# A change to a kernel

A Trainium2 kernel in raw Bass. Each change is traced through the code before it is run; then its result is given, and at the end why.

## The inputs

From the reference program:

~~~python
D_MODEL = 1024
BATCH = 1
SEQ = 512
DEPTH = 2
LRU_WIDTH = D_MODEL
LRU_BLOCKS = 8
LRU_BLOCK_W = LRU_WIDTH // LRU_BLOCKS
CONV_W = 4
LRU_C = 8.0
MLA_HEADS = 8
QK_NOPE = 128
QK_ROPE = 64
QK_HEAD = QK_NOPE + QK_ROPE
V_HEAD = D_MODEL // MLA_HEADS
Q_RANK = 256
KV_RANK = 128
ROPE_THETA = 10000.0
Q_BLOCK = 128
D_FF = -(-8 * D_MODEL // (3 * 256)) * 256
EPS = 1e-6
D_IN = LRU_WIDTH + Q_RANK + KV_RANK + QK_ROPE + 2 * D_MODEL
IN_SPLIT_POINTS = (LRU_WIDTH,
                   LRU_WIDTH + Q_RANK,
                   LRU_WIDTH + Q_RANK + KV_RANK,
                   LRU_WIDTH + Q_RANK + KV_RANK + QK_ROPE,
                   LRU_WIDTH + Q_RANK + KV_RANK + QK_ROPE + D_MODEL)
DEPTH_2 = 1
D_MIX = D_MODEL
MLSTM_WIDTH = D_MIX // 2
MLSTM_HEADS = 4
MLSTM_HEAD_DIM = MLSTM_WIDTH // MLSTM_HEADS
MLSTM_CHUNK = 64
CONV_WIDTH = 4
POOL_WIDTH = D_MIX - MLSTM_WIDTH
POOL_WINDOWS = (2, 4, 8, 16)
POOL_GROUPS = len(POOL_WINDOWS)
N_EXPERTS = 32
TOP_K = 4
def setup_inputs(seed=0):
    out = dict(first_inputs(seed))
    for name, value in second_inputs(seed + 1).items():
        if name != "x":
            out[name + "_2"] = value
    return out
def setup_inputs(seed=0):
    import zlib
    import numpy as np
    out = dict(_drawn_inputs(seed))
    spreads = {}
    factors = {'lru_ba': 8.0,
     'lru_bx': 4.388,
     'q_norm_g': 8.0,
     'kv_norm_g': 5.631,
     'ig_b_2': 64.0,
     'b_gate_2': 8.0,
     'b_up_2': 24.771,
     'b_down_2': 8.0,
     'head_norm_g_2': 2.855}
    for name, (base, spread) in spreads.items():
        noise = np.random.default_rng([zlib.crc32(name.encode()), seed]).standard_normal(out[name].shape)
        drawn = base * np.exp(spread * noise) if base else spread * noise
        out[name] = __import__('jax').numpy.asarray(drawn.astype(out[name].dtype))
    for name, factor in factors.items():
        out[name] = (out[name] * factor).astype(out[name].dtype)
    return out
~~~

## The kernel

This version passes the check below. Parts that the changes do not touch are left out, as marked.

~~~python
from contextlib import ExitStack
import numpy as np
import concourse.bass as bass
from concourse import mybir
F32 = mybir.dt.float32
F32R = mybir.dt.float32r
BF16 = mybir.dt.bfloat16
I32 = mybir.dt.int32
U32 = mybir.dt.uint32
ACT = mybir.ActivationFunctionType
ALU = mybir.AluOpType
AX = mybir.AxisListType
P = 128
D = 1024
S = 512
KD = D // P
NT = S // P
DEPTH = 2
HEADS = 8
NOPE, ROPE = 128, 64
QR, KVR = 256, 128
DFF = 2816
NF = DFF // P // 2
C_Q = D
C_KV = D + QR
C_KR = C_KV + KVR
C_GA = C_KR + ROPE
C_GB = C_GA + D
# ... lines 29 to 35 stand in the diff
K_MASK, K_TRI, K_LT = 390, 518, 646
K_INV, K_I32, K_I48 = 774, 790, 822
K_I64 = 892
NK = 1020
RAW_SLOTS, W_SLOTS = 4, 3
ADA_CHUNKS = 6 * D // 256
SLOT = 2048
class Signals:
    def __init__(self, nc, ctx, names, at, tag=""):
        self.sem = {n: ctx.enter_context(nc.semaphore(n + tag)) for n in names.split()}
        self.count = {n: 0 for n in self.sem}
        self.at, self.known = at, dict(at)
    def inc(self, name, number=None, also=(), n=1):
        self.count[name] += n
        for key in [(name, number), *also]:
            self.at[key] = (name, self.count[name])
        return self.sem[name], n
    def event(self, name, number=None):
        sem, value = self.known[name, number] if self.known else (next(iter(self.sem)), 1)
        return self.sem[sem], value
    def last(self, name):
        return self.sem[name], self.count[name]
# ... lines 58 to 66 left out
    for half in range(2):
# ... lines 68 to 80 left out
        self.sg, self.l, self.chunks, self.prev, self.used, self.hi = sg, l, chunks, prev, used, hi
# ... lines 82 to 129 left out
def column_sums(pe, out, sq, one, first, last):
    for t in range(NT):
        ins = pe.matmul(out[:, t:t + 1], sq[:, t * P:(t + 1) * P], one[:, 0:1], start=first and t == 0, stop=last, skip_group_check=True)
    return ins
def spread(pe, out, cols, ident):
    for t in range(NT):
        ins = pe.matmul(out[:, t * P:(t + 1) * P], cols[:, t:t + 1].broadcast_to([P, P]), ident, start=True, stop=True)
    return ins
def log1p(v, sg, sem, out, u, s, p):
    v.tensor_scalar(s, u, 2.0, None, ALU.add).then_inc(*sg.inc(sem))
    v.wait_ge(*sg.last(sem))
    v.reciprocal(s, s).then_inc(*sg.inc(sem))
# ... lines 142 to 151 left out
        v.tensor_scalar(out, out, 1.0 / n, None, ALU.add).then_inc(*sg.inc(sem))
        v.wait_ge(*sg.last(sem))
    v.scalar_tensor_tensor(out, out, 2.0, s, ALU.mult, ALU.mult).then_inc(*sg.inc(sem))
# ... lines 155 to 161 stand in the diff
        sp.wait_ge(*L.prev.sg.event("vec_used"))
    sp.dma_start(m["vec"][:], W["vecs"][l]).then_inc(*sg.inc("vec_in", n=16))
# ... lines 164 to 169 left out
    for n, (kind, i, _) in enumerate(L.chunks):
# ... lines 171 to 173 left out
        if n == 4:
            if L.prev:
                sp.wait_ge(*L.prev.sg.event("acc", FIRST_GROUP["fo", 2 * KD - 1]))
# ... lines 177 to 194 left out
        elif kind == "uq":
            parts = []
            for k in range(2):
                dst = raw[:, k * 1024:(k + 1) * 1024].rearrange("p (h n) -> p h n", h=4)
                src = w_uq[:, k, 4 * i:4 * i + 4, :]
# ... lines 200 to 209 left out
        else:
            half, j = divmod(i, KD)
            parts = [(raw[:, 0:NF * P].rearrange("p (k n) -> p k n", k=NF),
                      w_fo[:, half * NF:(half + 1) * NF, j * P:(j + 1) * P])]
        for dst, src in parts:
            sp.dma_start(dst, src).then_inc(*sg.inc(f"raw_in{slot}", also=[("raw", n)], n=16))
# ... lines 216 to 220 left out
SCALE = (NOPE + ROPE) ** -0.5
def layer_act(act, L, after, start, m, b):
    K, X, HH, sg = m["K"], m["X"], m["HH"], L.sg
    fed = [AHEAD if L.prev else 0]
# ... lines 225 to 227 left out
            fed[0] += 1
    def square(t, k):
# ... lines 230 to 235 stand in the diff
        elif L.prev:
            act.wait_ge(*L.prev.sg.event("stat", 2))
        else:
            act.wait_ge(*start.event("st_stat", KD - 1))
        out, sums = (m["rc"], b[4][:, 0:NT]) if t or L.prev else (m["rstd"], b[4][:])
        act.activation(out[:], sums, ACT.Sqrt, bias=K[:, eps:eps + 1], scale=1.0 / D).then_inc(*sg.inc("act_root", t))
        scale, shift = (8, 0) if t == 0 else (32, 24)
        act.wait_ge(*sg.event("ada_out", t))
        for k in range(KD):
            if t == 0 and not L.prev and k in (0, 4):
                feed(k // 4)
            act.wait_ge(*sg.event("dve_h", ("n", t, k)))
            if k >= 2:
                act.wait_ge(*sg.event("hl", (t, k - 2)))
            h = dict(scale=m["mod"][:, scale + k:scale + k + 1], bias=m["mod"][:, shift + k:shift + k + 1])
            act.activation(m["nh"][:, k % 2, :], m["nt"][:, k % 2, :], ACT.Identity, **h)
            act.activation(HH[:, k, :], m["nt"][:, k % 2, :], ACT.Identity, **h).then_inc(*sg.inc("act_hi", ("h", t, k)))
    norm(0, K_E6)
    act.wait_ge(*sg.event("absa"))
    act.activation(m["sm"][:, 8:16], m["sm"][:, 0:8], ACT.Exp, scale=-1.0).then_inc(*sg.inc("act_out", "expa"))
# ... lines 256 to 333 left out
    for h in range(-2, HEADS):
        if 0 <= h + 1 < HEADS:
            for q in Q_ORDER:
# ... lines 337 to 340 left out
                act.activation(m["P2"][:, (h + 1) % 2, P_AT[q]:P_AT[q] + w], score_bank(b, q), ACT.Exp,
                                       bias=m["nm"][:, n % 8:n % 8 + 1], scale=SCALE,
# ... lines 343 to 370 left out
    for q in range(2 * NF):
        half, j = divmod(q, NF)
# ... lines 373 to 392 left out
def layer_dve(v, L, after, start, m, b):
    f = lambda t: t.bitcast(F32)
    K, X, HH, HL, vec, mod, sg = m["K"], m["X"], m["HH"], m["HL"], m["vec"], m["mod"], L.sg
# ... lines 396 to 429 left out
    def norm(t):
        v.wait_ge(*sg.event("act_root", t))
        if t or L.prev:
            root = b[4]
            v.reciprocal(m["rc"][:], m["rc"][:]).then_inc(*sg.inc("dve_out", ("rc", t), also=[("rc", t)]))
            v.wait_ge(*sg.event("spread", t))
        else:
            root = m["rstd"]
# ... lines 438 to 448 left out
                v.tensor_tensor(HL[:, k - 1, :], m["nh"][:, (k - 1) % 2, :], f(HH)[:, k - 1, :],
                                ALU.subtract).then_inc(*sg.inc("dve_lo", ("h", t, k - 1), also=[("hl", (t, k - 1))]))
# ... lines 451 to 458 left out
    sm, hb = m["sm"], m["hb"]
# ... lines 460 to 553 left out
    for h in range(-2, HEADS):
        if 0 <= h + 1 < HEADS:
            for q in Q_ORDER:
                n = 4 * (h + 1) + q
                one = lambda t: m[t][:, n % 8:n % 8 + 1]
# ... lines 559 to 561 left out
                v.tensor_reduce(one("mx"), score_bank(b, q), AX.X, ALU.max).then_inc(*sg.inc("step_dve"))
                v.wait_ge(*sg.last("step_dve"))
                v.tensor_scalar(one("nm"), one("mx"), -SCALE, None, ALU.mult).then_inc(*sg.inc("dve_max", n, also=[("max", n)] + [("max", n - 2)] * (q == 2)))
        if h + 2 < HEADS:
# ... lines 566 to 569 left out
            v.tensor_tensor(m["qa"][:, a % 2, :], b[4][:], m["T"][:], ALU.mult).then_inc(*sg.inc("dve_qa", a, also=[("qa", a)]))
        if 0 <= h + 1 < HEADS:
            for q in Q_ORDER:
                n, w = 4 * (h + 1) + q, (q + 1) * P
                one = lambda t: m[t][:, n % 8:n % 8 + 1]
                v.wait_ge(*sg.event("act_exp", n))
                v.reciprocal(one("rec"), one("sum")).then_inc(*sg.inc("step_dve"))
                v.wait_ge(*sg.last("step_dve"))
                pp = m["P2"][:, (h + 1) % 2, P_AT[q]:P_AT[q] + w]
                v.tensor_scalar(pp, pp, one("rec"), None, ALU.mult).then_inc(*sg.inc("dve_p", n, also=[("p", n)]))
        if h >= 0:
            for kb in (2, 3):
# ... lines 582 to 585 left out
                v.tensor_copy(m["PT"][:, T_AT[kb]:T_AT[kb] + w], b[5 + kb % 2][:, 0:w]).then_inc(*sg.inc("dve_pt", (h, kb), also=[("pt", (h, kb))]))
# ... lines 587 to 589 left out
                feed(W_INDEX["out", h - 6])
            v.wait_ge(*sg.event("o", h))
            v.scalar_tensor_tensor(m["to"][:], m["tgb"][:, h, :], 1.0, b[7][:], ALU.add, ALU.mult).then_inc(*sg.inc("step_dve"))
# ... lines 593 to 598 stand in the diff
            k = (i * count + j) % KD
            v.wait_ge(*sg.event("acc", g + j))
            v.scalar_tensor_tensor(X[:, k, :], b[(g + j) % 4][:], mod[:, gain + k:gain + k + 1], X[:, k, :],
                                           ALU.mult, ALU.add).then_inc(*sg.inc("dve_free", g + j, also=[("free", g + j), *also]))
# ... lines 603 to 608 stand in the diff
    norm(1)
    for q in range(2 * NF):
        half, j = divmod(q, NF)
# ... lines 612 to 623 left out
        v.tensor_tensor(m["hidl"][:, j, :], fh, f(m["hidh"])[:, j, :], ALU.subtract).then_inc(*sg.inc("dve_lo", ("ff", q), also=[("ffl", q)]))
        if j == NF - 1:
            if half == 0 and not L.prev:
                v.wait_ge(*sg.event("ada_col", 15))
                modulate(b[7], 40, 48, ("vec_used", None))
            for jj in range(KD):
                feed(W_INDEX["fo", half * KD + jj] + 2)
                if half:
                    v.wait_ge(*sg.event("dve_free", FIRST_GROUP["fo", jj]))
                if half and jj == KD - 1:
# ... lines 634 to 639 stand in the diff
    one = K[:, K_ONE:K_ONE + P]
    def bank(g):
        if g >= 4:
            pe.wait_ge(*sg.event("free", g - 4))
        elif L.prev:
            pe.wait_ge(*L.prev.sg.event("free", GROUPS + g - 4))
        return b[g % 4]
# ... lines 647 to 657 stand in the diff
    def ada_columns(kind, i):
        r = L.ada_after.get((kind, i))
        if r is None:
            return
        which, chunk = L.ada[r]
# ... lines 663 to 665 left out
        for j in range(2):
            c = 2 * chunk + j
            ins = pe.matmul(b[7 if which == "own" else 6][:, c:c + 1], m["acc"][:, r % 2, j * P:(j + 1) * P], one[:, 0:1], start=True, stop=True)
        ins.then_inc(*sg.inc("pe_step", also=[("ada_col", r)]))
    def dense(kind, i, xh=HH, xl=HL, norm=None):
        n, g = W_INDEX[kind, i], FIRST_GROUP[kind, i]
        hi, lo = weights(n)
        for j in range(2):
            out = bank(g + j)
            for k in range(KD):
                c = k * 256 + j * P
                if norm is not None and j == 0:
                    pe.wait_ge(*sg.event("hl", (norm, k)))
                ins = split3(pe, out[:], hi[:, c:c + P], lo[:, c:c + P], xh[:, k, :], xl[:, k, :], k == 0, k == KD - 1)
            ins.then_inc(*sg.inc("pe_step", also=[("acc", g + j), *([("w_used", n)] if j else [])]))
# ... lines 681 to 716 left out
        ins = split3(pe, out[:], m["ckvh"][:, tok], m["ckvl"][:, tok], ukv_hi[:, c:c + 512], ukv_lo[:, c:c + 512], True, True)
# ... lines 718 to 723 left out
    for h in range(-2, HEADS):
# ... lines 725 to 737 left out
        if h + 2 < HEADS:
# ... lines 739 to 751 left out
            ins.then_inc(*sg.inc("pe_step", also=[("qr_acc", a)]))
# ... lines 753 to 755 left out
            ins.then_inc(*sg.inc("pe_step", also=[("kn_acc", a), *([("w_used", W_INDEX["uq", 0])] if a == 3 else []), *([("w_used", W_INDEX["uq", 1]), ("w_used", W_INDEX["ukv", 0])] if a == 7 else [])]))
        if h >= 0:
            for kb in range(4):
# ... lines 759 to 763 left out
                for q in range(kb, 4):
                    pe.wait_ge(*sg.event("p", 4 * h + q))
                    c = P_AT[q] + kb * P
                    ins = pe.transpose(b[5 + kb % 2][:, (q - kb) * P:(q - kb + 1) * P], m["P2"][:, h % 2, c:c + P], K[:, K_ID:K_ID + P])
                ins.then_inc(*sg.inc("pe_step", also=[("t", (h, kb))]))
# ... lines 769 to 774 left out
                                start=(kb == 0), stop=(kb == 3))
            ins.then_inc(*sg.inc("pe_step", also=[("o", h)]))
# ... lines 777 to 785 stand in the diff
            dense("fi", half * NF + j, norm=None if half or j else 1)
        for j in range(KD):
            i = half * KD + j
# ... lines 789 to 791 left out
            pe.wait_ge(*sg.event("ffl", half * NF + NF - 1))
            for k in range(NF):
                c = k * P
# ... lines 795 to 803 stand in the diff
    K = m["K"]
    if who == "sp":
        engine.dma_start(K[:], W["consts"][:, 0:K_KEPT]).then_inc(*sg.inc("st_k", n=16))
        engine.dma_start(m["mask0"][:], W["consts"][:, K_MASK:K_MASK + P]).then_inc(*sg.inc("st_k", n=16))
# ... lines 808 to 814 left out
    if who == "dve":
# ... lines 816 to 819 left out
        v.tensor_copy(m["idb"][:], K[:, K_ID:K_ID + P])
# ... lines 821 to 841 left out
        for t in range(0, 8):
            engine.wait_ge(*sg.event("st_xt", t))
            dst = m["X"][:, t, :]
# ... lines 845 to 897 left out
def tensors(nc, ctx):
    m = {}
    def at(name, kib, shape, dtype=F32):
        m[name] = nc.alloc_sbuf_tensor_at(name, [shape[0], *shape[1:]], dtype, offset=BASE + int(kib * KB))
# ... lines 902 to 939 left out
    at("fth", 172, [P, 2, S])
    at("fh", 176, [P, 2, S])
# ... lines 942 to 947 stand in the diff
    at("ang", 180, [P, S])
    at("rot", 182, [P, S])
# ... lines 950 to 955 left out
    o = up(int(202.125 * KB) + K_KEPT * 4)
    mix_tensors(at, o)
# ... lines 958 to 966 stand in the diff
BASE = 16512
def program(nc, W, at):
    with ExitStack() as ctx:
# ... lines 970 to 973 left out
        for l in range(DEPTH):
            sg = Signals(nc, ctx, LAYER_SIGNALS, at.setdefault(f"layer{l}", {}), f"_{l}")
            layers.append(Part(sg, l, layer_chunks(l), layers[-1] if l else None, "raw_used", "w_hi"))
        mix = Signals(nc, ctx, MIX_SIGNALS, at.setdefault("mix", {}))
        mixed = Part(mix, DEPTH, [(*c, True) for c in MIX_CHUNKS], layers[-1], "mix_used", "mix_hi")
# ... lines 979 to 982 left out
        W = dict(W, h2tok=nc.dram_tensor("h2_by_token", (S, D), F32).ap(),
                 ybuf=nc.dram_tensor("expert_results", ((MAXB + 1) * BLK, D), F32).ap(),
# ... lines 985 to 995 left out
        def blocks(eng, who):
            eng.wait_ge(*route.event("bei"))
            return eng.value_load(m["bei"][0:1, NB:NB + 1], min_val=1, max_val=MAXB)
        def zero_results(pool, first, count):
            with pool.Fori(0, count) as i:
                rows = W["ybuf"][bass.ds((first + i) * BLK, BLK), :].rearrange("t (h n d) -> (t h) n d", h=2, d=P)
                zero = m["zero"][:].rearrange("p (o d) -> p o d", o=1).broadcast_to([P, NT, P])
# ... lines 1003 to 1043 left out
def constants():
    K = np.zeros((P, NK), np.float32)
    i = np.arange(P)
    K[:, K_ID:K_ID + P] = np.eye(P)
# ... lines 1048 to 1050 left out
    half = ROPE // 2
    K[:, K_INVF] = (np.float64(10000.0) ** (-(np.arange(half) * 2) / ROPE)).astype(np.float32)[i % half]
    K[:, K_SG] = np.where((i >= 64) & (i < 96), -1.0, 1.0)
    K[:, K_PH] = np.where(i < 64, np.pi / 2, 0.0)
    K[:, K_TRI:K_TRI + P] = i[None, :] >= i[:, None]
# ... lines 1056 to 1060 left out
    K[:, K_E6], K[:, K_E5] = 1e-6, 1e-5
    return K
def columns(v):
# ... lines 1064 to 1070 stand in the diff
    for at, name in ((V2_FIN, "final_norm_g"), (V2_N1, "norm1_g_2"), (V2_CW, "conv_w_2"), (V2_HN, "head_norm_g_2"),
                     (V2_PS, "pool_scale_2"), (V2_N2, "norm2_g_2")):
        c = columns(i[name])
        v[:, at:at + c.shape[1]] = c
# ... lines 1075 to 1078 left out
    v[:, V2_PM] = p % EXPERTS
# ... lines 1080 to 1085 left out
EXPERTS, TOP = 32, 4
BLK = 64
MAXB = S * TOP // BLK + EXPERTS
MIN_BLOCKS = S * TOP // BLK
V2_FIN, V2_N1, V2_CW, V2_HN, V2_PS, V2_N2, V2_IG, V2_FG, V2_TOK, V2_PM, V2_HALF = 0, 8, 16, 48, 52, 56, 64, 65, 66, 70, 71
NV2 = 72
# ... lines 1092 to 1094 left out
BESIDE_AT = {x: n for n, x in enumerate(sum(BESIDE, []))}
# ... lines 1096 to 1098 left out
def mix_groups():
    first, g = {}, 0
    for c in MIX_CHUNKS:
        first[c] = g
# ... lines 1103 to 1109 stand in the diff
    f = lambda t: t.bitcast(F32)
    K, X, HH, HL, vec = m["K"], m["X"], m["HH"], m["HL"], m["vec2"]
    one = K[:, K_ONE:K_ONE + P]
    CC = len(MIX_CHUNKS)
    if who == "sp":
        sp = engine
        w_in, w_out = [W[n][0].rearrange("(k p) n -> p k n", p=P) for n in ("w_in_2", "w_out_2")]
# ... lines 1117 to 1123 stand in the diff
                sp.wait_ge(*sg.event("pre", 7))
                sp.dma_start(m["pw"][:], W["pool_w_2"][0].rearrange("g c d -> c g d")).then_inc(*sg.inc("mix_small", "pw", n=16))
                sp.dma_start(m["wr"][:], W["w_router_2"][0].rearrange("(k p) e -> p k e", p=P)).then_inc(*sg.inc("mix_router", n=16))
                sp.dma_start(m["brow"][:], W["b_router_2"].broadcast_to([P, EXPERTS])).then_inc(*sg.inc("mix_router", also=[("router", None)], n=16))
            for e in L.raw_free(n):
                sp.wait_ge(*e)
            src = w_out[:, :, i * 256:(i + 1) * 256] if kind == "out" else \
                w_in[:, :, MIX_COLUMN[kind] + i * 256:MIX_COLUMN[kind] + i * 256 + 256]
            sp.dma_start(m["RAW"][:, L.raw(n), :].rearrange("p (k n) -> p k n", k=KD), src).then_inc(*sg.inc(f"mix_raw{L.raw(n)}", also=[("raw", n)], n=16))
        return
    if who == "pool":
        pool = engine
        pool.wait_ge(*sg.event("hl", KD - 1))
        for i, name in enumerate(("b_gate_2", "b_up_2", "b_down_2")):
            pool.dma_start(m["bf"][:, i, :], W[name][0].rearrange("e (q n) -> (e q) n", q=4)).then_inc(*sg.inc("mix_bias", also=[("bias", None)], n=16))
        pool.wait_ge(*sg.event("bias"))
        for j in range(3):
# ... lines 1141 to 1144 left out
            if j < 2:
                pool.tensor_tensor(m["bf"][:], m["bf"][:], m["bt"][:, j], ALU.subtract).then_inc(*sg.inc("mix_split", also=[("rest", j)]))
# ... lines 1147 to 1149 left out
    if who == "act":
        act = engine
        fed = [AHEAD]
        def feed(upto):
# ... lines 1154 to 1171 stand in the diff
        tanh_n = 0
        for n, (kind, i) in enumerate(MIX_CHUNKS):
            feed(n + 2)
            g = MIX_FIRST[kind, i]
            if kind == "qk":
                for j in range(2):
# ... lines 1178 to 1180 left out
                    act.activation(m["xpad"][:, j, 3:3 + S], b[(g + j) % 4][:], ACT.Copy).then_inc(*sg.inc("mix_free_act", also=[("free", g + j)]))
                for j in range(2):
# ... lines 1183 to 1185 left out
                    act.activation(m["stm"][:, j, :], m["qk"][:, 2 * i + j, :], ACT.Tanh, scale=0.5).then_inc(*sg.inc("mix_out_act", also=[("qkt", 2 * i + j)]))
            elif kind == "v":
                for j in range(4):
                    act.wait_ge(*sg.event("acc", g + j))
                    act.activation(m["v2"][:, j, 2 * i:2 * i + 2, 0:MD], b[(g + j) % 4][:, 0:256].rearrange("p (h c) -> p h c", h=2), ACT.Copy).then_inc(*sg.inc("mix_free_act", also=[("free", g + j)]))
                if i == 0:
                    act.wait_ge(*sg.event("row_abs"))
                    act.activation(m["row"][0:4, 2, :], m["row"][0:4, 1, :], ACT.Exp, scale=-1.0).then_inc(*sg.inc("mix_out_act", also=[("row_exp", None)]))
                else:
                    act.wait_ge(*sg.event("row_m"))
                    act.activation(m["row"][0:4, 2, :], m["row"][0:4, 1, :], ACT.Exp, scale=-1.0).then_inc(*sg.inc("mix_out_act", also=[("row_em", None)]))
# ... lines 1197 to 1236 left out
        act.activation(m["rs16"][:], m["vv"][:], ACT.Sqrt, bias=K[:, K_E5:K_E5 + 1]).then_inc(*sg.inc("mix_out_act", also=[("rs_root", None)]))
        act.wait_ge(*sg.event("rs"))
        for h in range(MH):
# ... lines 1240 to 1242 left out
            ins.then_inc(*sg.inc("mix_out_act", also=[("hn_act", h)]))
        for h in range(MH):
            act.wait_ge(*sg.event("ym", h))
            act.activation(HH[:, h, :], m["hm"][:, h, :], ACT.Copy).then_inc(*sg.inc("mix_out_act", also=[("ymh", h)]))
        def square(k):
            act.wait_ge(*sg.event("x2", k))
            if k >= 2:
                act.wait_ge(*sg.event("rsq_used", k - 2))
            act.activation(m["sq"][:, k % 2, :], X[:, k, :], ACT.Square).then_inc(*sg.inc("mix_out_act", also=[("rsq", k)]))
# ... lines 1252 to 1258 left out
    if who == "dve":
        v = engine
        fed = [AHEAD]
        def feed(upto):
# ... lines 1263 to 1292 stand in the diff
            g = MIX_FIRST[kind, i]
            if kind == "gate":
                v.wait_ge(*sg.event("acc", g))
                v.tensor_scalar(row(0), b[g % 4][0:4, :], vec[0:4, V2_IG:V2_IG + 1], None, ALU.add).then_inc(*sg.inc("mix_free_dve", also=[("free", g)]))
                v.wait_ge(*sg.event("acc", g + 1))
                v.tensor_scalar(row(5), b[(g + 1) % 4][0:4, :], vec[0:4, V2_FG:V2_FG + 1], None, ALU.add).then_inc(*sg.inc("mix_free_dve", also=[("free", g + 1)]))
                v.wait_ge(*sg.event("free", g + 1))
                v.tensor_scalar(row(3), row(5), -1.0, None, ALU.mult).then_inc(*sg.inc("mix_dve"))
                v.wait_ge(*sg.last("mix_dve"))
                v.tensor_tensor(row(1), row(5), row(3), ALU.max).then_inc(*sg.inc("mix_out_dve", also=[("row_abs", None)]))
            elif kind == "qk":
                for j in range(2):
                    blk = 2 * i + j
                    pre, pad = m["qk"][:, blk, :], m["xpad"][:, j, :]
                    cw = lambda t: vec[:, V2_CW + 8 * t + blk:V2_CW + 8 * t + blk + 1]
                    v.wait_ge(*sg.event("free", g + j))
                    v.tensor_scalar(pre, pad[:, 0:S], cw(0), None, ALU.mult).then_inc(*sg.inc("mix_dve"))
                    v.wait_ge(*sg.last("mix_dve"))
                    v.scalar_tensor_tensor(pre, pad[:, 1:1 + S], cw(1), pre, ALU.mult, ALU.add).then_inc(*sg.inc("mix_dve"))
                    v.wait_ge(*sg.last("mix_dve"))
                    v.scalar_tensor_tensor(pre, pad[:, 2:2 + S], cw(2), pre, ALU.mult, ALU.add).then_inc(*sg.inc("mix_dve"))
                    v.wait_ge(*sg.last("mix_dve"))
                    v.scalar_tensor_tensor(pre, pad[:, 3:3 + S], cw(3), pre, ALU.mult, ALU.add).then_inc(*sg.inc("mix_out_dve", also=[("pre", blk)]))
                for j in range(2):
                    blk = 2 * i + j
                    v.wait_ge(*sg.event("qkt", blk))
                    v.scalar_tensor_tensor(m["qk"][:, blk, :], m["stm"][:, j, :], 1.0, m["qk"][:, blk, :], ALU.add, ALU.mult).then_inc(*sg.inc("mix_out_dve", also=[("qk_done", blk)]))
# ... lines 1320 to 1322 left out
                v.tensor_scalar(row(3), row(3), 0.0, None, ALU.max).then_inc(*sg.inc("mix_dve"))
                v.wait_ge(*sg.last("mix_dve"))
                v.tensor_tensor(row(3), row(3), row(1), ALU.add).then_inc(*sg.inc("mix_dve"))
                v.wait_ge(*sg.last("mix_dve"))
                v.tensor_scalar(row(3), row(3), -1.0, None, ALU.mult).then_inc(*sg.inc("mix_dve"))
# ... lines 1328 to 1330 left out
                v.tensor_tensor_scan(row(4), row(6), row(3), 0.0, ALU.mult, ALU.add).then_inc(*sg.inc("mix_dve"))
                v.wait_ge(*sg.last("mix_dve"))
                v.tensor_tensor(row(0), row(0), row(4), ALU.subtract).then_inc(*sg.inc("mix_dve"))
                v.wait_ge(*sg.last("mix_dve"))
                v.tensor_tensor_scan(row(5), row(0), row(0), 0.0, ALU.max, ALU.max).then_inc(*sg.inc("mix_dve"))
                v.wait_ge(*sg.last("mix_dve"))
                v.tensor_tensor(row(1), row(4), row(5), ALU.add).then_inc(*sg.inc("mix_out_dve", also=[("row_m", None)]))
# ... lines 1338 to 1348 left out
                v.tensor_copy(m["gcol"][:], b[5][:, 0:32]).then_inc(*sg.inc("mix_out_dve", also=[("gcol", None)]))
# ... lines 1350 to 1358 left out
        def pooled(gi):
            v.wait_ge(*sg.event("emptied", ("u", gi)))
            u = src = m["upad"][:, gi % 2, :]
            for d in range(gi + 1):
                to = m["spad"][:, d % 2, :]
                v.tensor_tensor(to[:, 16:16 + S], src[:, 16:16 + S], src[:, 16 - (1 << d):16 - (1 << d) + S], ALU.add).then_inc(*sg.inc("mix_dve"))
                v.wait_ge(*sg.last("mix_dve"))
                src = to
# ... lines 1367 to 1371 left out
            v.tensor_tensor(pl[:, 0:w], src[:, 16:16 + w], m["inv"][:, 0:w], ALU.mult).then_inc(*sg.inc("mix_dve"))
            v.wait_ge(*sg.last("mix_dve"))
            v.tensor_tensor(pl[:, 0:w], pl[:, 0:w], u[:, 16:16 + w], ALU.subtract).then_inc(*sg.inc("mix_out_dve", also=[("pooled", gi)]))
# ... lines 1375 to 1380 left out
                v.tensor_tensor(m["dnc"][:, two], den, m["gcol"][:, 16 + 8 * half + h:16 + 8 * half + h + 5:4], ALU.max).then_inc(*sg.inc("mix_dve"))
# ... lines 1382 to 1388 left out
                ins = v.scalar_tensor_tensor(m["dnc"][:, two], den, -1.0, m["dnc"][:, two], ALU.mult, ALU.max)
# ... lines 1390 to 1399 left out
            v.tensor_tensor(m["vv"][:, c], m["mv"][:, c, 1], m["dnc"][:, c], ALU.mult).then_inc(*sg.inc("mix_dve"))
            v.wait_ge(*sg.last("mix_dve"))
            v.tensor_tensor(m["vv"][:, c], m["vv"][:, c], m["dnc"][:, c], ALU.mult).then_inc(*sg.inc("mix_out_dve", also=[("spreads", None)]))
# ... lines 1403 to 1412 left out
        for j in range(3):
            v.wait_ge(*sg.event("yph", j))
            v.tensor_tensor(HL[:, 4 + j, :], m["yp"][:, j, :], f(HH)[:, 4 + j, :], ALU.subtract).then_inc(*sg.inc("mix_out_dve", also=[("ypl", j)]))
        centred(MH - 1)
        v.wait_ge(*sg.event("yph", 3))
        v.tensor_tensor(HL[:, 7, :], m["yp"][:, 3, :], f(HH)[:, 7, :], ALU.subtract).then_inc(*sg.inc("mix_out_dve", also=[("ypl", 3)]))
        v.wait_ge(*sg.event("rs_root"))
        v.reciprocal(m["rs16"][:], m["rs16"][:]).then_inc(*sg.inc("mix_out_dve", also=[("rs", None)]))
        v.wait_ge(*sg.event("rs"))
        for h in range(MH):
            for q in (0, 1):
                hc = m["hc"][:, h, q * P:(q + 1) * P]
                ins = v.tensor_scalar(hc, hc, m["rs16"][:, 4 * h + q:4 * h + q + 1], None, ALU.mult)
            ins.then_inc(*sg.inc("mix_out_dve", also=[("hn_dve", h)]))
        for h in range(MH + 1):
            if h < MH:
                v.wait_ge(*sg.event("turned", h))
                v.wait_ge(*sg.event("tho", h))
                v.tensor_tensor(m["hm"][:, h, :], b[4 + h][:], m["tho"][:, h, :], ALU.mult).then_inc(*sg.inc("mix_out_dve", also=[("ym", h)]))
# ... lines 1432 to 1437 stand in the diff
                k = 2 * i + j
# ... lines 1439 to 1454 stand in the diff
                pe.wait_ge(*sg.event("free", g - 4))
            else:
                pe.wait_ge(*L.prev.sg.event("free", GROUPS + g - 4))
            return b[g % 4]
        def scored(k):
# ... lines 1460 to 1469 stand in the diff
            return m["WHI"][:, L.w(n), :], m["WLO"][:, L.w(n), :]
        for kind, i in MIX_CHUNKS[:MIX_AT["u", 0]]:
            n, g = MIX_AT[kind, i], MIX_FIRST[kind, i]
            hi, lo = weights(kind, i)
            for j in range(MIX_GROUPS[kind]):
                o = bank(g + j)
                for k in range(KD):
                    if kind == "v":
                        tok = slice(j * P, (j + 1) * P)
                        ins = split3(pe, o[:, 0:256], HH[:, k, tok], HL[:, k, tok], hi[:, k * 256:(k + 1) * 256],
                                     lo[:, k * 256:(k + 1) * 256], k == 0, k == KD - 1)
                    else:
                        c = k * 256 + j * (4 if kind == "gate" else P)
                        if n == 0 and j == 0:
                            pe.wait_ge(*sg.event("hl", k))
                        ins = split3(pe, o[:], hi[:, c:c + P], lo[:, c:c + P], HH[:, k, :], HL[:, k, :], k == 0, k == KD - 1)
                ins.then_inc(*sg.inc("mix_pe", also=[("acc", g + j), *([("w_used", n)] if j == MIX_GROUPS[kind] - 1 else [])]))
        ident = K[:, K_ID:K_ID + P]
# ... lines 1488 to 1491 left out
        ins.then_inc(*sg.inc("mix_pe", also=[("gcol_t", None)]))
# ... lines 1493 to 1553 left out
        def out_part(k, half):
# ... lines 1555 to 1562 left out
            for j in range(4):
                d = 4 + j if half == 0 else j
                pe.wait_ge(*sg.event("yml" if half else "ypl", j))
                c = d * 256 + (k % 2) * P
                ins = split3(pe, b[k % 4][:], hi[:, c:c + P], lo[:, c:c + P], HH[:, d, :], HL[:, d, :], d == 4, d == 3)
            if half:
                ins.then_inc(*sg.inc("mix_pe", also=[("out", k), *([("w_used", MIX_AT["out", k // 2])] if k % 2 else [])]))
        def turn(h):
# ... lines 1571 to 1574 left out
            ins.then_inc(*sg.inc("mix_pe", also=[("turned", h)]))
# ... lines 1576 to 1584 left out
        for k in range(KD):
            if k >= 4:
                out_part(k, 0)
            out_part(k, 1)
            if k >= 3:
# ... lines 1590 to 1595 stand in the diff
    at("qk", 128, [P, KD, S])
    at("hm", 128, [P, MH, S])
    at("v2", 144, [P, NT, MH, V_COL])
# ... lines 1599 to 1607 left out
    at("spad", 191.25, [P, 2, S + 16])
    at("bf", 186.25, [P, 3, 256])
    at("bt", 189.25, [P, 3, 3, 256], BF16)
# ... lines 1611 to 1617 stand in the diff
        for n in shape[1:]:
            size *= n
        o += (size + 31) // 32 * 32
# ... lines 1621 to 1630 left out
class LoopSignals(Signals):
    def total(self, sem):
        return self.known.get(("total", sem), ("", 1))[1]
    def value(self, name, number=None):
        return self.known.get((name, number), ("", 1))[1]
# ... lines 1636 to 1638 left out
    def event(self, name, number=None, loop=None, back=0):
        if not self.known:
            return self.sem["mo_pe"], loop + 1
        sem, value = self.known[name, number]
        total = self.total(sem)
        return self.sem[sem], loop * total + (value + total * ((sem in MOE_SEEDED) - back))
def route_program(engine, who, sg, m, b, W, mo, mix):
    K, X, vec = m["K"], m["X"], m["vec2"]
    one = K[:, K_ONE:K_ONE + P]
    ident = K[:, K_ID:K_ID + P]
    if who == "sp":
        sp = engine
        sp.wait_ge(*mix.event("out", KD - 1))
        for dst, src in ((m["lt"][:], W["consts"][:, K_LT:K_LT + P]), (m["i32"][:], W["consts"][:, K_I32:K_I32 + EXPERTS]),
                         (m["i48"][:], W["consts"][:, K_I48:K_I48 + NB + 1]), (m["i64"][:], W["consts"][:, K_I64:K_I64 + P])):
# ... lines 1654 to 1663 left out
    if who == "act":
# ... lines 1665 to 1670 left out
        for g in range(8):
            t, half = g // 2, slice((g % 2) * 512, (g % 2 + 1) * 512)
# ... lines 1673 to 1679 left out
        for t in range(NT):
            ins = act.activation(m["gates"][:, 4 * t:4 * t + 4], m["mxm"][:, 8 * t:8 * t + 4], ACT.Exp,
                                 bias=m["nmx"][:, t:t + 1], accum_out=m["gs"][:, t:t + 1])
        ins.then_inc(*sg.inc("ro_act", "gexp", also=[("gexp", None)]))
        act.drain().then_inc(mo.sem["mo_act"], mo.total("mo_act"))
    if who == "dve":
        v = engine
        L, mx, mi = m["L"], m["mxm"], m["mi"]
# ... lines 1688 to 1717 left out
        cnt, nb, incl, excl, be = m["cnt"][:], m["nb"][:], m["incl"][:], m["excl"][:], m["bef"][:]
# ... lines 1719 to 1859 left out
                sp.wait_ge(*sg.event("used", c, loop=i, back=1)).then_inc(sg.sem[f"mo_raw{c}"], 16)
# ... lines 1861 to 1871 left out
            sp.wait_ge(*sg.event("used", c, loop=count, back=1)).then_inc(sg.sem[f"mo_raw{c}"], 16)
# ... lines 1873 to 1897 left out
def moe_dve(v, sg, m, b, count):
    gc, uc, th, hh = m["gc"][:], m["uc"][:], m["th"][:], m["hh"][:]
# ... lines 1900 to 1915 left out
def moe_pe(pe, sg, m, b, count):
# ... lines 1917 to 1919 left out
    def bias(out, sel, w):
# ... lines 1921 to 1969 left out
    turn(b[6], m["hh"]).then_inc(sg.sem["mo_last"], 1)
# ... lines 1971 to 1976 left out
        ins = products(c, b[2], m["hT"])
# ... lines 1978 to 2073 left out
    at = {}
    for _ in range(2):
        nc = _bacc.Bacc("TRN2", target_bir_lowering=False, num_devices=1)
        W = {n: nc.dram_tensor(n, a.shape, mybir.dt.from_np(a.dtype), kind="ExternalInput").ap() for n, a in arrays.items()}
# ... lines 2078 to 2081 left out
~~~

## The check

Each version is built for the chip and then run in the instruction-level simulator with its race detector on. The run must end, and the outputs must be finite and agree with the reference within bounds. A version can fail by a data race, a semaphore race, a deadlock, NaN or inf, wrong values, a read of memory that it has not written, or a refusal by the build. The simulator fills memory that was never written with NaN and refuses most reads of bytes that still belong to an earlier tile.

## Change 1, to the kernel above

~~~diff
--- before.py
+++ after.py
@@ -29,7 +29,7 @@
 KB = 1024
 LRU_C = 8.0
 V_BADA, V_CW, V_CB, V_BA, V_BX, V_AP, V_QG, V_KVG = 0, 48, 80, 88, 96, 104, 112, 114
-NVEC = 115
+V_FIN, NVEC = 115, 123
 K_ID, K_J2, K_ONE = 0, 128, 256
 K_INVF, K_SG, K_PH, K_E6, K_E5, K_MOD = 384, 385, 386, 387, 388, 389
 K_KEPT = 390
@@ -155,7 +155,7 @@
     v.wait_ge(*sg.last(sem))
 LAYER_SIGNALS = """step_act step_dve raw_in0 raw_in1 raw_in2 raw_in3 vec_in lruw_in raw_used w_hi pe_step
     act_free dve_free act_out dve_out act_sq act_root act_hi dve_h dve_lo act_exp act_pt act_qk
-    dve_max dve_p dve_qa dve_pt dve_y ada_out"""
+    dve_max dve_p dve_qa dve_pt dve_y dve_sum ada_out"""
 def layer_loads(sp, L, start, m, W):
     sg, l = L.sg, L.l
     if L.prev:
@@ -230,6 +230,10 @@
         if (t, k) >= (1, 2):
             act.wait_ge(*sg.event("sq_used", (t, k - 2) if k >= 2 else (t - 1, KD - 2 + k)))
         act.activation(m["sq"][:, k % 2, :], X[:, k, :], ACT.Square).then_inc(*sg.inc("act_sq", (t, k)))
+        if t == 2 and L.l == DEPTH - 1:
+            if k >= 2:
+                act.wait_ge(*sg.event("sqg_used", k - 2))
+            act.activation(m["sqg"][:, k % 2, :], X[:, k, :], ACT.Square, scale=m["vec"][:, V_FIN + k:V_FIN + k + 1]).then_inc(*sg.inc("act_sq", ("g", k)))
     def norm(t, eps):
         if t:
             act.wait_ge(*sg.event("stat", t))
@@ -593,6 +597,21 @@
             v.wait_ge(*sg.last("step_dve"))
             v.tensor_tensor(m["ya"][:, h, :], m["ya"][:, h, :], m["to"][:], ALU.add).then_inc(*sg.inc("dve_y", h, also=[("y", h)]))
     low_y(HEADS - 1)
+    def add_square(t, k):
+        if not 0 < k < KD - 1:
+            return
+        sets = [("sq", "sums", t, "sq_used", lambda n: (t, n), (t, k))]
+        if t == 2 and L.l == DEPTH - 1:
+            sets.append(("sqg", "sumg", "g", "sqg_used", lambda n: n, ("g", k)))
+        for src, dst, key, used, number, squared in sets:
+            v.wait_ge(*sg.event("act_sq", squared))
+            if k > 1:
+                v.wait_ge(*sg.event("summed", (key, k - 1)))
+            elif t == 2 and key == 2:
+                v.wait_ge(*sg.event("stat", 1))
+            before = m[src][:, 0, :] if k == 1 else m[dst][:]
+            v.tensor_tensor(m[dst][:], before, m[src][:, k % 2, :], ALU.add).then_inc(
+                *sg.inc("dve_sum", also=[("summed", (key, k)), (used, number(k)), *([(used, number(0))] if k == 1 else [])]))
     def residual(kind, i, count, gain, also=()):
         g = FIRST_GROUP[kind, i]
         for j in range(count):
@@ -603,6 +622,8 @@
     for i in range(4):
         feed(W_INDEX["out", i] + 2)
         residual("out", i, 2, 16, [("x", None)])
+        for k in (2 * i - 1, 2 * i):
+            add_square(1, k)
     if not L.prev:
         v.wait_ge(*sg.event("ada_col", 11))
         modulate(b[7], 34, 40, ("ada_out", 1))
@@ -634,6 +655,8 @@
                     for n in range(AHEAD):
                         low(v, m, after, n)
                 residual("fo", half * KD + jj, 1, 40)
+                if half:
+                    add_square(2, jj - 1)
     v.wait_ge(*sg.event("dve_free", FIRST_GROUP["fo", 2 * KD - 1]))
 def layer_pe(pe, L, m, b):
     K, HH, HL, sg = m["K"], m["HH"], m["HL"], L.sg
@@ -647,11 +670,21 @@
     def weights(n):
         pe.wait_ge(*sg.event("w", n))
         return m["WHI"][:, L.w(n), :], m["WLO"][:, L.w(n), :]
-    def stat(t, blocks):
-        for k in blocks:
-            pe.wait_ge(*sg.event("act_sq", (t, k)))
-            ins = column_sums(pe, b[4], m["sq"][:, k % 2, :], one, k == 0, k == KD - 1)
-            ins.then_inc(*sg.inc("pe_step", also=[("sq_used", (t, k)), *([("stat", t)] if k == KD - 1 else [])]))
+    def stat(t):
+        k = KD - 1
+        both = t == 2 and L.l == DEPTH - 1
+        pe.wait_ge(*sg.event("summed", (t, k - 1)))
+        column_sums(pe, b[4][:, 0:NT], m["sums"], one, True, False)
+        if both:
+            pe.wait_ge(*sg.event("summed", ("g", k - 1)))
+            column_sums(pe, b[5][:, 0:NT], m["sumg"], one, True, False)
+        pe.wait_ge(*sg.event("act_sq", (t, k)))
+        ins = column_sums(pe, b[4][:, 0:NT], m["sq"][:, k % 2, :], one, False, True)
+        if both:
+            ins.then_inc(*sg.inc("pe_step", also=[("sums", t)]))
+            pe.wait_ge(*sg.event("act_sq", ("g", k)))
+            ins = column_sums(pe, b[5][:, 0:NT], m["sqg"][:, k % 2, :], one, False, True)
+        ins.then_inc(*sg.inc("pe_step", also=[("sq_used", (t, k)), ("stat", t)]))
     def root(t):
         pe.wait_ge(*sg.event("rc", t))
         spread(pe, b[4], m["rc"], K[:, K_ID:K_ID + P]).then_inc(*sg.inc("pe_step", also=[("spread", t)]))
@@ -777,9 +810,7 @@
     pe.wait_ge(*sg.event("yl", KD - 1))
     for i in range(4):
         dense("out", i, m["yh"], m["yl"])
-        if i:
-            stat(1, (2 * i - 2, 2 * i - 1))
-    stat(1, (KD - 2, KD - 1))
+    stat(1)
     root(1)
     for half in range(2):
         for j in range(NF):
@@ -795,9 +826,7 @@
                 ins = split3(pe, out[:], hi[:, c:c + P], lo[:, c:c + P], m["hidh"][:, k, :], m["hidl"][:, k, :], k == 0, k == NF - 1)
             ins.then_inc(*sg.inc("pe_step", also=[("acc", g), ("w_used", n)]))
             ada_columns("fo", i)
-            if half and j >= 2:
-                stat(2, (j - 2,))
-    stat(2, (KD - 2, KD - 1))
+    stat(2)
 ADA_DVE = [i for i in range(FIRST_ADA) if i % 3]
 START_SIGNALS = "st_sq st_stat st_x st_k st_c st_pos st_dve st_xt st_ev st_sin st_eva st_ada " + " ".join(f"st_w{i}" for i in range(FIRST_ADA))
 def start_program(engine, who, sg, m, b, W):
@@ -942,6 +971,9 @@
     at("nt", 180, [P, 2, S])
     at("nh", 184, [P, 2, S])
     at("rstd", 188, [P, S])
+    at("sums", 188, [P, S])
+    at("sqg", 180, [P, 2, S])
+    at("sumg", 184, [P, S])
     at("sq", 190, [P, 2, S])
     at("posi", 176, [P, S], I32)
     at("posf", 178, [P, S])
@@ -958,9 +990,14 @@
     moe_tensors(at)
     for name, n, dt in (("vec", NVEC, F32), ("mod", 48, F32), ("acc", 512, F32), ("idb", P, BF16), ("maskb", P, BF16),
                         ("c", 8, F32), ("sm", 48, F32), ("hb", 32, F32), ("mx", 8, F32), ("nm", 8, F32),
-                        ("sum", 8, F32), ("rec", 8, F32), ("rc", 4, F32), ("warm", 1, F32), ("zero", P, F32)):
+                        ("sum", 8, F32), ("rec", 8, F32), ("rc", 4, F32), ("zero", P, F32)):
         shape = [P, 2, 256] if name == "acc" else [P, n]
         at(name, o / KB, shape, dt)
+        if name == "sm":
+            at("rc2", o / KB, [P, NT])
+            at("gsum", (o + 32) / KB, [P, NT])
+        if name == "mx":
+            at("warm", o / KB, [P, 1])
         o += up(n * (2 if dt == BF16 else 4))
     assert BASE + o <= 229368, o
     return m
@@ -1064,7 +1101,7 @@
     return np.ascontiguousarray(np.asarray(v).reshape(-1, P).T)
 def layer_vectors(i, l):
     parts = [i["b_ada"][l], i["conv_w"][l], i["conv_b"][l], i["lru_ba"][l], i["lru_bx"][l], i["lru_a_param"][l],
-             i["q_norm_g"][l], i["kv_norm_g"][l]]
+             i["q_norm_g"][l], i["kv_norm_g"][l], i["final_norm_g"]]
     return np.concatenate([columns(p) for p in parts], axis=1)
 def block_vectors(i):
     v = np.zeros((P, NV2), np.float32)
@@ -1103,7 +1140,7 @@
         g += MIX_GROUPS[c[0]]
     return first
 MIX_FIRST = mix_groups()
-MIX_SIGNALS = """mix_act mix_dve mix_pe mix_raw0 mix_raw1 mix_raw2 mix_raw3 mix_used mix_hi mix_small mix_free_act
+MIX_SIGNALS = """mix_act mix_dve mix_pe mix_raw0 mix_raw1 mix_raw2 mix_raw3 mix_used mix_hi mix_gain mix_small mix_free_act
     mix_free_dve mix_out_act mix_out_dve mix_router mix_bias mix_split mix_terms"""
 def mix_program(engine, who, L, m, b, W):
     sg = L.sg
@@ -1117,7 +1154,9 @@
         for n, (kind, i) in enumerate(MIX_CHUNKS):
             if n == RAW_SLOTS:
                 sp.wait_ge(*L.prev.sg.event("dve_free", FIRST_GROUP["fo", 2 * KD - 1]))
-                for dst, src in ((vec[:], W["vecs2"]), (m["tri"][:], W["consts"][:, K_TRI:K_TRI + P]),
+                sp.dma_start(vec[:], W["vecs2"]).then_inc(*sg.inc("mix_gain", also=[("gains", None)], n=16))
+                sp.wait_ge(*L.prev.sg.event("act_sq", ("g", KD - 1)))
+                for dst, src in ((m["tri"][:], W["consts"][:, K_TRI:K_TRI + P]),
                                  (m["inv"][:], W["consts"][:, K_INV:K_INV + 16])):
                     sp.dma_start(dst, src).then_inc(*sg.inc("mix_small", also=[("small", None)], n=16))
             if (kind, i) == ("u", 1):
@@ -1154,18 +1193,10 @@
             while fed[0] <= min(upto, CC - 1):
                 high(act, m, L, fed[0])
                 fed[0] += 1
-        for t in range(2):
-            if t:
-                for k in range(KD):
-                    act.wait_ge(*sg.event("x1", k))
-                    if k >= 2:
-                        act.wait_ge(*sg.event("sq_used", k - 2))
-                    act.activation(m["sq"][:, k % 2, :], X[:, k, :], ACT.Square).then_inc(*sg.inc("mix_out_act", also=[("sq", k)]))
-                act.wait_ge(*sg.event("stat"))
-            else:
-                act.wait_ge(*L.prev.sg.event("stat", 2))
-            e = K_E5 if t else K_E6
-            act.activation(m["rc"][:], b[4 + t][:, 0:NT], ACT.Sqrt, bias=K[:, e:e + 1], scale=1.0 / D).then_inc(*sg.inc("mix_out_act", also=[("root", t)]))
+        act.wait_ge(*L.prev.sg.event("sums", 2))
+        act.activation(m["rc"][:], b[4][:, 0:NT], ACT.Sqrt, bias=K[:, K_E6:K_E6 + 1], scale=1.0 / D).then_inc(*sg.inc("mix_out_act", also=[("root", 0)]))
+        act.wait_ge(*sg.event("gsum"))
+        act.activation(m["rc2"][:], m["gsum"][:], ACT.Sqrt, bias=K[:, K_E5:K_E5 + 1], scale=1.0 / D).then_inc(*sg.inc("mix_out_act", also=[("root", 1)]))
         for k in range(KD):
             act.wait_ge(*sg.event("h", k))
             act.activation(HH[:, k, :], m["nh"][:, k % 2, :], ACT.Copy).then_inc(*sg.inc("mix_out_act", also=[("hh", k)]))
@@ -1263,30 +1294,40 @@
             while fed[0] <= min(upto, CC - 1):
                 low(v, m, L, fed[0])
                 fed[0] += 1
-        v.wait_ge(*sg.event("small"))
+        v.wait_ge(*sg.event("gains"))
         v.tensor_scalar(vec[:, V2_HN:V2_HN + 4], vec[:, V2_HN:V2_HN + 4], 0.5, None, ALU.mult).then_inc(*sg.inc("mix_dve"))
         v.wait_ge(*sg.last("mix_dve"))
-        for t in range(2):
-            v.wait_ge(*sg.event("root", t))
-            v.reciprocal(m["rc"][:], m["rc"][:]).then_inc(*sg.inc("mix_out_dve", also=[("rc", t)]))
-            v.wait_ge(*sg.event("spread", t))
-            if t == 0:
-                for k in range(KD):
-                    v.scalar_tensor_tensor(X[:, k, :], X[:, k, :], vec[:, V2_FIN + k:V2_FIN + k + 1], b[4][:],
-                                           ALU.mult, ALU.mult).then_inc(*sg.inc("mix_out_dve", also=[("x1", k)]))
-                continue
-            for k in range(KD + 1):
-                if k < KD:
-                    if k >= 2:
-                        v.wait_ge(*sg.event("hh", k - 2))
-                        v.wait_ge(*sg.event("hl", k - 2))
-                    v.scalar_tensor_tensor(m["nh"][:, k % 2, :], X[:, k, :], vec[:, V2_N1 + k:V2_N1 + k + 1], b[5][:],
-                                           ALU.mult, ALU.mult).then_inc(*sg.inc("mix_out_dve", also=[("h", k)]))
-                if k:
-                    v.wait_ge(*sg.event("h", k - 1))
-                    v.wait_ge(*sg.event("hh", k - 1))
-                    v.tensor_tensor(HL[:, k - 1, :], m["nh"][:, (k - 1) % 2, :], f(HH)[:, k - 1, :],
-                                    ALU.subtract).then_inc(*sg.inc("mix_out_dve", also=[("hl", k - 1)]))
+        v.tensor_tensor(m["gg"][:], vec[:, V2_FIN:V2_FIN + KD], vec[:, V2_N1:V2_N1 + KD], ALU.mult).then_inc(*sg.inc("mix_dve"))
+        v.wait_ge(*sg.last("mix_dve"))
+        v.wait_ge(*sg.event("root", 0))
+        v.reciprocal(m["rc"][:], m["rc"][:]).then_inc(*sg.inc("mix_out_dve", also=[("rc", 0)]))
+        v.wait_ge(*L.prev.sg.event("stat", 2))
+        v.wait_ge(*sg.event("rc", 0))
+        v.tensor_tensor(m["gsum"][:], b[5][:, 0:NT], m["rc"][:], ALU.mult).then_inc(*sg.inc("mix_dve"))
+        v.wait_ge(*sg.last("mix_dve"))
+        v.tensor_tensor(m["gsum"][:], m["gsum"][:], m["rc"][:], ALU.mult).then_inc(*sg.inc("mix_out_dve", also=[("gsum", None)]))
+        v.wait_ge(*sg.event("root", 1))
+        v.reciprocal(m["rc2"][:], m["rc2"][:]).then_inc(*sg.inc("mix_dve"))
+        v.wait_ge(*sg.last("mix_dve"))
+        v.tensor_tensor(m["rc2"][:], m["rc2"][:], m["rc"][:], ALU.mult).then_inc(*sg.inc("mix_out_dve", also=[("rc", 1)]))
+        v.wait_ge(*sg.event("spread", 1))
+        for k in range(KD + 1):
+            if k < KD:
+                if k >= 2:
+                    v.wait_ge(*sg.event("hh", k - 2))
+                    v.wait_ge(*sg.event("hl", k - 2))
+                v.scalar_tensor_tensor(m["nh"][:, k % 2, :], X[:, k, :], m["gg"][:, k:k + 1], b[5][:],
+                                       ALU.mult, ALU.mult).then_inc(*sg.inc("mix_out_dve", also=[("h", k)]))
+            if k:
+                v.wait_ge(*sg.event("h", k - 1))
+                v.wait_ge(*sg.event("hh", k - 1))
+                v.tensor_tensor(HL[:, k - 1, :], m["nh"][:, (k - 1) % 2, :], f(HH)[:, k - 1, :],
+                                ALU.subtract).then_inc(*sg.inc("mix_out_dve", also=[("hl", k - 1)]))
+        v.wait_ge(*sg.event("spread", 0))
+        for k in range(KD):
+            v.scalar_tensor_tensor(X[:, k, :], X[:, k, :], vec[:, V2_FIN + k:V2_FIN + k + 1], b[4][:],
+                                   ALU.mult, ALU.mult).then_inc(*sg.inc("mix_out_dve", also=[("x1", k)]))
+        v.wait_ge(*sg.event("small"))
         row = lambda r: m["row"][0:4, r, :]
         for n, (kind, i) in enumerate(MIX_CHUNKS):
             feed(n + 2)
@@ -1432,6 +1473,13 @@
             if h:
                 v.wait_ge(*sg.event("ymh", h - 1))
                 v.tensor_tensor(HL[:, h - 1, :], m["hm"][:, h - 1, :], f(HH)[:, h - 1, :], ALU.subtract).then_inc(*sg.inc("mix_out_dve", also=[("yml", h - 1)]))
+        def add_square(k):
+            v.wait_ge(*sg.event("rsq", k))
+            if k > 1:
+                v.wait_ge(*sg.event("summed", k - 1))
+            before = m["sq"][:, 0, :] if k == 1 else m["sums"][:]
+            v.tensor_tensor(m["sums"][:], before, m["sq"][:, k % 2, :], ALU.add).then_inc(
+                *sg.inc("mix_out_dve", also=[("summed", k), ("rsq_used", k), *([("rsq_used", 0)] if k == 1 else [])]))
         for i in range(4):
             feed(MIX_AT["out", i] + 2)
             for j in range(2):
@@ -1439,16 +1487,14 @@
                 v.wait_ge(*sg.event("out", k))
                 v.wait_ge(*sg.event("x1", k))
                 v.tensor_tensor(X[:, k, :], X[:, k, :], b[k % 4][:], ALU.add).then_inc(*sg.inc("mix_free_dve", also=[("x2", k)]))
+                if k >= 2:
+                    add_square(k - 1)
     if who == "pe":
         pe = engine
         def root(t):
             pe.wait_ge(*sg.event("rc", t))
-            spread(pe, b[4 + t], m["rc"], K[:, K_ID:K_ID + P]).then_inc(*sg.inc("mix_pe", also=[("spread", t)]))
+            spread(pe, b[4 + t], m["rc2" if t else "rc"], K[:, K_ID:K_ID + P]).then_inc(*sg.inc("mix_pe", also=[("spread", t)]))
         root(0)
-        for k in range(KD):
-            pe.wait_ge(*sg.event("sq", k))
-            ins = column_sums(pe, b[5], m["sq"][:, k % 2, :], one, k == 0, k == KD - 1)
-            ins.then_inc(*sg.inc("mix_pe", also=[("sq_used", k), *([("stat", None)] if k == KD - 1 else [])]))
         root(1)
         def bank(g):
             if g >= 4:
@@ -1460,10 +1506,10 @@
             pe.wait_ge(*sg.event("x2", k))
             for t in range(NT):
                 pe.matmul(b[4 + t][:, 0:EXPERTS], X[:, k, t * P:(t + 1) * P], m["wr"][:, k, :], start=(k == 0), stop=(k == KD - 1), skip_group_check=True)
-            pe.wait_ge(*sg.event("rsq", k))
+        def squares(of, last):
             for t in range(NT):
-                ins = pe.matmul(b[4 + t][:, EXPERTS:EXPERTS + 1], m["sq"][:, k % 2, t * P:(t + 1) * P], one[:, 0:1], start=False, stop=(k == KD - 1), skip_group_check=True)
-            ins.then_inc(*sg.inc("mix_pe", also=[("rsq_used", k), *([("logits", None)] if k == KD - 1 else [])]))
+                ins = pe.matmul(b[4 + t][:, EXPERTS:EXPERTS + 1], of[:, t * P:(t + 1) * P], one[:, 0:1], start=False, stop=last, skip_group_check=True)
+            return ins
         def weights(kind, i):
             n = MIX_AT[kind, i]
             pe.wait_ge(*sg.event("w", n))
@@ -1590,6 +1636,10 @@
                 scored(k - 3)
         for k in range(KD - 3, KD):
             scored(k)
+        pe.wait_ge(*sg.event("summed", KD - 2))
+        squares(m["sums"], False)
+        pe.wait_ge(*sg.event("rsq", KD - 1))
+        squares(m["sq"][:, (KD - 1) % 2, :], True).then_inc(*sg.inc("mix_pe", also=[("logits", None)]))
 def score_place(b, s):
     return [b[4][:], b[5][:, 0:3 * P], b[4][:, 0:2 * P], b[5][:, 3 * P:S]][s]
 def mix_tensors(at, tail):
@@ -1611,7 +1661,7 @@
     at("pw", 195.375, [P, 4, P])
     at("pl", 198.125, [P, 2, S])
     o = tail
-    for name, shape in (("vec2", [P, NV2]), ("tri", [P, P]), ("inv", [P, 16]), ("gcol", [P, 32]), ("st6", [P, 4, 6]), ("mv", [P, 16, 2]), ("dnc", [P, 16]), ("vv", [P, 16]), ("rs16", [P, 16]),
+    for name, shape in (("vec2", [P, NV2]), ("gg", [P, KD]), ("tri", [P, P]), ("inv", [P, 16]), ("gcol", [P, 32]), ("st6", [P, 4, 6]), ("mv", [P, 16, 2]), ("dnc", [P, 16]), ("vv", [P, 16]), ("rs16", [P, 16]),
                         ("wr", [P, KD, EXPERTS]), ("brow", [P, EXPERTS])):
         at(name, o / KB, shape)
         size = 4
~~~

### Trace

1. Hunks in order.
- Constants: `V_FIN, NVEC = 115, 123`. The layer signals gain `dve_sum`.
- ACT layer: `square(t, k)` also writes `sqg` when t = 2 in layer 1.
- DVE layer: new `add_square` adds squares into `sums` and `sumg`, called after the `out` and second-half `fo` residuals.
- PE layer: `stat(t)` makes one or two short sums, in `b[4]` and `b[5]`, and adds event `sums`.
- Tensors: `sums` at 188, `sqg` at 180, `sumg` at 184; `rc2` and `gsum` inside `sm`; `warm` on `mx`.
- Host: `final_norm_g` joins the layer vectors.
- Mix SP: `vec2` moves to `mix_gain`, and `tri`/`inv` wait for the last gained square.
- Mix ACT, DVE, PE: both roots come from layer sums, `x1` moves after `h`, and router squares are summed on DVE. The mix tail gains `gg`.

2. Tail space. 202.125 KiB is 206976 bytes, plus 390*4 gives 208536, rounded to 32 gives 208544. The tail holds vec 512, mod 192, acc 2048, idb 256, maskb 256, c 32, sm 192, hb 128, four 8-column tensors 128, rc 32, zero 512: 4288 in all. So o = 212832 and `BASE + o` = 229344, under 229368. The 32 bytes that vec grows by are those that `warm` gave back. (`up` is not printed; rounding to 32 is the assumed case.)

3. Vector width: 48+32+8+8+8+8+2+1 = 115, plus 8 is 123, so `V_FIN + k` covers 115..122. Those columns come with the DMA of `vec[:]`, long before t = 2.

4. Does the mix tail overwrite vec too early? Offsets from the tail: `vec2` 0..288, `gg` 288..320, `tri` 320..832. `V_FIN` lies at 460..492, so `vec2` misses it while `tri` hits it. ACT may still read it when the last residual is done; `sp.wait_ge(*L.prev.sg.event("act_sq", ("g", KD - 1)))` stands between the two loads and closes this. `tri` also covers mod (512..704), whose last DVE reader is covered by the `dve_free` wait. `gg` covers vec columns 72..79, convolution weights read far earlier. The mix tail ends at 2592, inside acc; `sm` begins at 3296, so `rc2` and `gsum` are clear of it.

5. `sq` slots in a layer. For t = 1 DVE calls k = -1,0 then 1,2 then 3,4 then 5,6; the guard drops -1 and 0. The first add reads slots 0 and 1 and raises `sq_used` for 0 and 1; k = 6 raises (1,6). ACT square (1,2) needs (1,0), (1,7) needs (1,5), (2,0) needs (1,6) from the add, and (2,1) needs (1,7) from `stat(1)`. Every number has a producer. For t = 2, jj = 2..7 gives k = 1..6. `sqg_used` 0..6 covers ACT's 0..5.

6. Can `sums` be overwritten before PE reads it? At t = 2, k = 1 the branch `v.wait_ge(*sg.event("stat", 1))` orders it. Each later add waits for `summed` of k-1, which the Trainium skill's VectorE page calls for: the DRAIN does not make a same-engine read-after-write safe. In layer 0, `sums` shares bytes with `rstd`, which DVE read in norm(0), before later `step_dve` waits on its own work that cover that read. In layer 1, norm(0) starts from the previous `stat` 2, after PE's read.

7. `sqg` covers `nt` (180..184), `sumg` the first half of `nh`. `nt` was last read by ACT, which also writes `sqg`, but only after waiting for `ff_hid`, which DVE raises after its `act_hi` waits; `nh` was last read by DVE, which writes `sumg`, but only after waiting for its own later `dve_free` counts. `fth` and `fh` occupy 172..180. The addresses of `yh`, `yl`, `hidh`, `hidl` are left out, so their distance from 188..190 during `out` cannot be checked.

8. Stat accumulation. In `b[4]`, t = 0 has start and clears the bank's bits; t = 1..3 find clear bits and overwrite. The second call has start false and adds columns 0..3. `b[5]` has the same sequence in another bank, so neither start damages the other. `sums` is raised on the last `b[4]` matmul, and PE matmuls finish in order, so ACT reads `b[4]` while PE writes only `b[5]`.

9. Mix roots. ACT writes `rc` from `b[4]`; DVE inverts it and raises `rc` 0; PE then overwrites `b[4]`, after ACT's read. DVE waits `stat` 2 and its own `rc`, reads `b[5]` with one PSUM input, and builds `gsum`. ACT then makes `rc2`, and DVE multiplies in `rc`. `rc` 1 follows DVE's read of `b[5]`, so PE's spread into `b[5]` is ordered. Algebra: the sum of (g x)^2 times rc^2 is the sum of squares of the normalised x; h = x * g * n1 * rc * rc2 matches the old result.

10. Moved `x1`. X is scaled after the h loop, so h sees the unscaled X, as `gg` needs. Does PE overwrite `b[4]` while x1 reads it? The projections use banks 0..3. Row work and `qk_done` come from DVE after the x1 loop in program order, and scores and the column transposes depend on them. The `out` addition still has the `x1` wait. `gains` guards the early reads of `vec`, `small` now precedes the chunk loop, and `pw` on the same semaphore is issued only after `pre` 7.

11. Removed mix waits: `sq_used`, `stat` and the per-k sums went with the loop that filled `sq`. Pool's bias loads at 186.25 still wait for `hl` 7, which follows all reads of `nh`, `sums` and `sq` from the layer.

12. Router sums. After x2 k, DVE adds k-1 for k = 2..7, so 1..6. ACT squares 2..7 need `rsq_used` 0..5, all produced. Square k-1 depends on x2 k-1, already raised, so no cycle appears. PE adds `sums` (0..6), then slot 1 (k = 7). Column 32 of each bank had its bit cleared by the k = 0 start matmul, so the first `squares` overwrites and the second adds. `logits` sits on the last one. `spad` already shares this region, but readers of `upad` or `bt` near 188..190 are partly unprinted.

13. Is the `warm` alias a race? `warm` shares `mx` column 0. Its uses are left out; in the start phase they would be ordered long before `mx`, and no printed layer line writes it. Semaphores grow by three, two layers at 30 plus mix at 19.

14. A blocking check: DVE waits for ACT squares before its next residual. Each needs only an X already written, earlier adds and, for (2,1), PE's `stat(1)`. ACT's weight feeds there are partly unprinted; a feed waiting on a finished PE chunk would not close a loop.

15. No fault follows from the printed lines. The riskiest new access is ACT's read of `V_FIN` beside the `tri` load, closed by the SP wait on `("g", KD - 1)`. The remaining risk is hidden aliases at 188..190 and of `warm`. The forecast is a pass.

Verdict before the run: it passes the check (chance of passing: 77 in 100).

### Result

The version passed the check. It also gave the right result on a Trainium2 chip.

## Why change 1 passed

A near version failed with a semaphore race:

~~~text
SemaphoreRace: DVE (I-6034) waits for semaphore $189 mix_small >= 16, which can be met by SP (I-627) (incremented it to 16) and also by SP (I-630) (incremented it to 48): on hardware the wait may pass after either.
~~~

From that version to this one (the hunks that bear on the fault; 4 others are left out):

~~~diff
--- before.py
+++ after.py
@@ -1141,5 +1141,5 @@
     return first
 MIX_FIRST = mix_groups()
-MIX_SIGNALS = """mix_act mix_dve mix_pe mix_raw0 mix_raw1 mix_raw2 mix_raw3 mix_used mix_hi mix_small mix_free_act
+MIX_SIGNALS = """mix_act mix_dve mix_pe mix_raw0 mix_raw1 mix_raw2 mix_raw3 mix_used mix_hi mix_gain mix_small mix_free_act
     mix_free_dve mix_out_act mix_out_dve mix_router mix_bias mix_split mix_terms"""
 def mix_program(engine, who, L, m, b, W):
@@ -1155,10 +1155,9 @@
             if n == RAW_SLOTS:
                 sp.wait_ge(*L.prev.sg.event("dve_free", FIRST_GROUP["fo", 2 * KD - 1]))
-                vec_all = vec[:]
-                for dst, src in ((vec_all, W["vecs2"]), (m["tri"][:], W["consts"][:, K_TRI:K_TRI + P]),
+                sp.dma_start(vec[:], W["vecs2"]).then_inc(*sg.inc("mix_gain", also=[("gains", None)], n=16))
+                sp.wait_ge(*L.prev.sg.event("act_sq", ("g", KD - 1)))
+                for dst, src in ((m["tri"][:], W["consts"][:, K_TRI:K_TRI + P]),
                                  (m["inv"][:], W["consts"][:, K_INV:K_INV + 16])):
-                    sp.dma_start(dst, src).then_inc(*sg.inc("mix_small", also=[("small", None), *([("gains", None)] if dst is vec_all else [])], n=16))
-                    if dst is vec_all:
-                        sp.wait_ge(*L.prev.sg.event("act_sq", ("g", KD - 1)))
+                    sp.dma_start(dst, src).then_inc(*sg.inc("mix_small", also=[("small", None)], n=16))
             if (kind, i) == ("u", 1):
                 sp.wait_ge(*sg.event("pre", 7))
~~~

The place most easily broken is the DVE wait on `("gains", None)`, which guards the first use of `vec`. In the near version the `vec`, `tri` and `inv` loads all increment `mix_small`: running totals 16, 32, 48. The early wait asks for 16 and the SP never waits for a load to land; `("g", KD - 1)` only orders ACT's reads. The message reports exactly this: `mix_small >= 16` can be met by I-627 (to 16) or I-630 (to 48), likely the `vec` and `inv` loads.

The deciding rule is in the message, and the Trainium skill's DMA page supports it: loads in flight on one semaphore can fill each other's count, and completion is not FIFO per issuing engine. On a chip `vec` could be read before it landed (not run for the near version).

The passing version puts the `vec` load alone on `mix_gain`, so 16 there has one source. Until `pw` is issued, `mix_small` then carries only `tri` and `inv`, and `small` waits for their full 32. The later `pw` load on `mix_small` is issued after `sp.wait_ge(*sg.event("pre", 7))`, which DVE raises after passing `small`.

The trace in hindsight. The forecast was right. Step 10 decided it: "`gains` guards the early reads of `vec`", with `pw` held behind `pre` 7. It did not say that `gains` is safe because `mix_gain` has a single load, and the last step ranked the `tri` overlay as riskiest instead. Recounts hold: 229344 bytes, tail end 2592, `sm` at 3296, 30 and 19 semaphores. Step 12 is loose: "`spad` already shares this region" holds for `sq` (190 to 194), but `spad` starts at 191.25 and misses `sums` at 188 to 190. Steps 2, 7, 12, 13 and 14 leaned on left-out lines (`up`, `yh`/`hidh` addresses, `upad`/`bt` readers, `warm`, ACT feeds); the simulator pass settles these for the simulator, and the chip run only gave the right result.

To carry over. When a change adds an early wait for one of several loads, check that every other load that increments the same semaphore, and that the wait does not count, is ordered after the wait or after the loads that it counts; without that order, a partial count on a shared DMA semaphore does not name which load has landed.
